# A change to a kernel

A Trainium2 kernel in raw Bass. Each change is traced through the code before it is run; then its result is given, and at the end why.

## The inputs

From the reference program:

~~~python
D_MODEL = 1024
BATCH = 1
SEQ = 256
DEPTH = 1
DEC_BATCH = 8
DEC_SEQ = 1
PAST_LEN = 2048
PAGE_SIZE = 128
D_RNN = D_MODEL
RNN_HEADS = 16
RNN_BLOCK = D_RNN // RNN_HEADS
CONV_W = 4
RG_C = 8.0
SSD_EXPAND = 2
D_INNER = SSD_EXPAND * D_MODEL
SSD_HEAD_DIM = 64
SSD_HEADS = D_INNER // SSD_HEAD_DIM
SSD_GROUPS = 4
HEADS_PER_GROUP = SSD_HEADS // SSD_GROUPS
D_STATE = 128
SSD_CONV_DIM = D_INNER + 2 * SSD_GROUPS * D_STATE
CHUNK = 128
N_EXPERTS = 32
TOP_K = 4
D_EXPERT = D_MODEL
SWIGLU_LIMIT = 7.0
SWIGLU_ALPHA = 1.702
EXPERT_BLOCK = 128
EPS = 1e-6
IN_SPLITS = (D_RNN,
             2 * D_RNN,
             2 * D_RNN + D_INNER,
             2 * D_RNN + D_INNER + SSD_CONV_DIM,
             2 * D_RNN + D_INNER + SSD_CONV_DIM + SSD_HEADS,
             2 * D_RNN + D_INNER + SSD_CONV_DIM + SSD_HEADS + D_MODEL)
N_IN = IN_SPLITS[-1] + D_MODEL
kernel_name = 'hybrid_rglru_ssd_moe_step'
~~~

The reference program's inputs, by name, type and shape:

~~~text
x_prompt: float32 [1, 256, 1024]
x_sample: float32 [8, 1, 1024]
state_lru_conv: float32 [1, 8, 3, 1024]
state_lru_h: float32 [1, 8, 1024]
state_ssd_conv: float32 [1, 8, 3, 3072]
state_ssd: float32 [1, 8, 32, 64, 128]
norm_mix: float32 [1, 1024]
w_in: float32 [1, 1024, 9248]
conv_lru_w: float32 [1, 4, 1024]
conv_lru_b: float32 [1, 1024]
w_rg: float32 [1, 16, 64, 64]
b_rg: float32 [1, 16, 64]
w_ig: float32 [1, 16, 64, 64]
b_ig: float32 [1, 16, 64]
lam: float32 [1, 1024]
w_proj_a: float32 [1, 1024, 1024]
conv_ssd_w: float32 [1, 4, 3072]
conv_ssd_b: float32 [1, 3072]
dt_bias: float32 [1, 32]
a_log: float32 [1, 32]
d_skip: float32 [1, 32]
ssd_norm: float32 [1, 2048]
w_proj_b: float32 [1, 2048, 1024]
w_out: float32 [1, 1024, 1024]
norm_ffn: float32 [1, 1024]
w_router: float32 [1, 1024, 32]
b_router: float32 [1, 32]
w_gate_up: float32 [1, 32, 1024, 2048]
b_gate_up: float32 [1, 32, 2048]
w_down: float32 [1, 32, 1024, 1024]
b_down: float32 [1, 32, 1024]
norm_final: float32 [1024]
~~~

## The kernel

This version passes the check below. Parts that the changes do not touch are left out, as marked.

~~~python
from contextlib import ExitStack
import concourse.bass as bass
from concourse import mybir
from concourse.alu_op_type import AluOpType as ALU
ACT = mybir.ActivationFunctionType
F32 = mybir.dt.float32
U32 = mybir.dt.uint32
I32 = mybir.dt.int32
AXX = mybir.AxisListType.X
P = 128
D = 1024
KT = D // P
TP = 256
TS = 8
NT = TP + TS
# ... lines 16 to 22 left out
E, TOPK, SLOTS = 32, 4, 64
MAXP = -(-NT // SLOTS)
EPS = 1e-6
# ... lines 26 to 28 left out
NCONV = 32
GATE, Z, GA, GB, NPLAIN = 0, 8, 24, 32, 40
# ... lines 31 to 36 left out
BIG = 4 * SLOT
HALF = BIG // 2
# ... lines 39 to 46 left out
def build(nc, a):
    with ExitStack() as ctx:
        def sb(name, shape, dt=F32):
            return ctx.enter_context(nc.sbuf_tensor(name, shape, dt))
        def sem(name):
            return ctx.enter_context(nc.semaphore(name))
        ring = sb("ring", [P, NSLOT * SLOT])
        pc_t = sb("plain_conv", [P, (NPLAIN + NCONV) * NT])
        plain_t, conv_t = pc_t[:, 0:NPLAIN * NT], pc_t[:, NPLAIN * NT:(NPLAIN + NCONV) * NT]
        xT_t = sb("xT", [P, KT * NT])
        exn_t = sb("exn", [P, SLOT + KT * NT])
        ex_t, xnT_t = exn_t[:, 0:SLOT], exn_t[:, SLOT:SLOT + KT * NT]
        ident = sb("ident", [P, P])
        ones = sb("ones", [P, P])
        before = sb("before", [P, P])
# ... lines 62 to 71 left out
        xT, xnT = (v[:, :].rearrange("p (k n) -> p k n", n=NT) for v in (xT_t, xnT_t))
# ... lines 73 to 130 left out
        bc = [v.rearrange("p (b w n) -> p b w n", b=4, w=2) for v in (conv_t[:, BT * NT:BT * NT + 1024], arena(7168, 1024))]
# ... lines 132 to 136 left out
        u_tok = [exn_t[:, D * t:D * t + D] for t in range(2)]
# ... lines 138 to 148 left out
        xt = plain_t[:, 0:D].rearrange("p (k s) -> p k s", k=KT)
        ht_last = plain_t[:, 0:512].rearrange("p (c s) -> p c s", c=4)
        y_out = plain_t[:, D:2 * D]
        bias_rows = plain_t[:, D:2 * D]
        n_final = conv_t[:, 0:D]
# ... lines 154 to 159 stand in the diff
                size = 1
                for n in shape:
                    size *= n
# ... lines 163 to 172 left out
        scratch = scratch_in(plain_t[:, 2 * D:LOW], LOW - 2 * D)
        one_of = scratch(E + 2)
        slot_of = scratch(3, E + 2)
        top = scratch(3, 8)
        scratch = scratch_in(conv_t[:, BIG:NCONV * NT], NCONV * NT - BIG)
        mark, gates_e = scratch(3, E), scratch(3, E)
        most, passes_f, passes = scratch(1), scratch(1), scratch(1).bitcast(I32)
        scratch = scratch_in(exn_t[:, 4096:4160], 64)
        steps_f, rstd_u, gate_sum, ssq_p = scratch(MAXP), scratch(3), scratch(3), scratch(3)
        ssq, ssq_h = scratch(3), scratch(3, 2)
        pg = rstd_t[:, 0:3 * P].rearrange("p (t w s) -> p t w s", t=3, w=2)
        pgt = rstd_t[:, 3 * P:3 * P + NT]
# ... lines 185 to 187 left out
        eps_col = small[:, 712:713]
        y_rms = rstd[:, 0, :]
        ROWS = (P, P, TS)
# ... lines 191 to 194 left out
        ps = [ctx.enter_context(nc.psum_tensor(f"bank{i}", [P, 512], F32)) for i in range(8)]
# ... lines 196 to 208 left out
        index = {name: n for n, (name, _) in enumerate(uses)}
        assert len(index) == len(uses)
        nth = {name: sum(w == who for _, w in uses[:index[name]]) for name, who in uses}
        def bank(name):
            return ps[2 + index[name] % 6]
        filled, emptied = sem("psum_filled"), {"v": sem("psum_emptied_by_dve"), "s": sem("psum_emptied_by_act")}
        def open_bank(name):
            if index[name] >= 6:
                prev, who = uses[index[name] - 6]
                nc.tensor.wait_ge(emptied[who], nth[prev] + 1)
            return bank(name)
        def take_bank(eng, name):
            eng.wait_ge(filled, index[name] + 1)
            return bank(name)
        names = """a_ready y_half y_half_copied left_scaled out_left ac_stored acc2_emptied acc_emptied acc_ready bc_stored bias_loaded router_set branch_gated down_bias_loaded cdec_exp
            cdec_ready comb_emptied comb_filled conv_done conv_step da_exp dec_exp dec_in diag_ready
            dskip_loaded dskip_spread dt_exp dt_z ex_set fin_filled final_loaded fs_stored0 fs_stored1
            g1_ready ga_ready gated_ready gates_exp gates_in gates_loaded gates_set copy_ready u1_ready h_ready
            ha_ready heads_loaded hist_loaded hist_stored hl_stored ht_filled ht_ready ident_set lam_abs lam_exp
# ... lines 228 to 234 stand in the diff
        st_loaded, st_stored = [sem(f"st_loaded{i}") for i in range(4)], [sem(f"st_stored{i}") for i in range(4)]
        place = [(2, 1), (0, 1), (1, 1), (0, 2), (2, 2), (3, 1), (1, 2), (0, 3)]
        m_spread, c_spread = [sem(f"m_spread{i}") for i in range(2)], [sem(f"c_spread{i}") for i in range(2)]
        x_loaded = [sem(f"x_loaded{t}") for t in range(3)]
        bc_landed = [sem(f"bc_landed{i}") for i in range(2)]
        p_comb = [ps[6], ps[7], ps[4], ps[5]]
        p_u = [[ps[2], ps[6]], [ps[3], ps[7]], [ps[4], ps[5]]]
# ... lines 242 to 248 stand in the diff
        unit_landed = [sem(f"unit_landed{i}") for i in range(PLACES)]
        half_landed = [sem(f"half_landed{i}") for i in range(PLACES)]
        columns_landed = [sem(f"columns_landed{i}") for i in range(2)]
# ... lines 252 to 259 left out
        def mm(out, w, x, start, stop):
            return nc.tensor.matmul(out, w, x, start=start, stop=stop)
        block = ctx.enter_context(nc.Block())
        @block.sync
        def _(sp):
# ... lines 265 to 312 left out
            def load_columns(j, c, n, h, landed):
                dst = unit[n][:, HALF:BIG].rearrange("p (s n) -> p s n", s=4)
                sp.dma_start(dst[:, :, 512 * h:512 * h + 512], unit_of(j, c)[:, 4:8, 512 * h:512 * h + 512]).then_inc(landed, 16)
            for w, k in ((a["w_proj_a"], KT), (a["w_proj_b"], 2 * KT), (a["w_out"], KT)):
                width = SLOT // k
                wv = w[0].rearrange("(k p) c -> p k c", p=P)
                for c in range(D // width):
# ... lines 320 to 325 left out
                    if k == 2 * KT and c == 4:
                        sp.wait_ge(S["ysum_ready"], GROUPS + 1)
                        sp.wait_ge(S["yz_ready"], GROUPS + 1)
                        sp.wait_ge(filled, index["gb3"] + 1)
# ... lines 330 to 342 left out
            def load_pair(p, m, q, first=0, split=(), final=False):
# ... lines 344 to 358 left out
                if final:
# ... lines 360 to 362 left out
            def load_pairs(p):
# ... lines 364 to 370 left out
                load_pair(p, PAIRS // PLACES, 0, final=True)
            load_pairs(0)
            sp.wait_ge(S["passes_ready"], 1)
            n_passes = sp.value_load(passes[TS - 1:TS, 0:1], min_val=1, max_val=MAXP)
            with sp.If(n_passes > 1):
                with sp.Fori(1, n_passes) as p:
# ... lines 377 to 380 left out
                    load_half(0, 3, 3, 1, half_landed[3])
                    for h in range(2):
                        load_half(0, 4, 4, h, half_landed[4] if h else unit_landed[4])
# ... lines 384 to 395 stand in the diff
            nc.gpsimd.memset(ones[:, :], 1.0)
            link(nc.gpsimd.memset(ident[:, :], 0.0))
            nc.gpsimd.affine_select(out=ident[:, :], in_=ident[:, :], compare_op=ALU.not_equal, fill=1.0,
                                    base=0, pattern=[[-1, P]], channel_multiplier=1).then_inc(S["ident_set"], 1)
            nc.gpsimd.memset(cmask[:, :], 0.0)
            link(nc.gpsimd.memset(before[:, :], 1.0))
            nc.gpsimd.affine_select(out=cmask[:, :], in_=cmask[:, :], compare_op=ALU.is_ge, fill=NEG,
                                    base=0, pattern=[[1, P]], channel_multiplier=-1)
            nc.gpsimd.affine_select(out=before[:, :], in_=before[:, :], compare_op=ALU.is_gt, fill=0.0,
# ... lines 405 to 407 left out
            nc.gpsimd.iota(e_no[:, :], pattern=[[1, E]], base=0, channel_multiplier=0,
# ... lines 409 to 420 left out
            def outer_product(i):
                nc.gpsimd.tensor_tensor(outer[0], bc[0][:, i, 0].unsqueeze(1).to_broadcast([P, 16, NS]),
                                        x_s[:, :, i].unsqueeze(2).to_broadcast([P, 16, NS]), ALU.mult).then_inc(S["outer_ready"], 1)
            pool.wait_ge(S["diag_ready"], 1)
            nc.gpsimd.dma_start(ac_dram[:, :], acT[:, 0:TP]).then_inc(S["ac_stored"], 16)
            pool.wait_ge(S["silu_done"], 2)
            nc.gpsimd.dma_start(x_dram.rearrange("(t q) b -> q t b", q=P), conv[:, XS:XS + 16, TP:NT]).then_inc(S["xs_out"], 16)
            pool.wait_ge(S["xs_out"], 16)
            nc.gpsimd.dma_start(x_s, x_dram.rearrange("(r l) b -> r l b", r=P)).then_inc(S["xs_back"], 16)
            def spread(dst, c, g, landed):
                nc.gpsimd.dma_start(dst, ac_dram[HPG * g:HPG * g + HPG, CHUNK * c:CHUNK * c + CHUNK].unsqueeze(0)
                                    .to_broadcast([P, HPG, CHUNK])).then_inc(landed, 16)
            def load_bc(half):
                for g in range(GROUPS):
                    src = bc_dram[4 * half:4 * half + 4, :].rearrange("b (w g n) -> g b w n", w=2, g=GROUPS)[g]
                    nc.gpsimd.dma_start(bc[half][32 * g:32 * g + 32], src.unsqueeze(0).to_broadcast([32, 4, 2, NS])).then_inc(bc_landed[half], 16)
            def spread_m(i):
                spread(m_dec[i % 2], i // GROUPS, i % GROUPS, m_spread[i % 2])
# ... lines 439 to 441 left out
            pool.wait_ge(filled, index["ho"] + 1)
            pool.wait_ge(S["conv_done"], 2)
            spread_m(0)
            pool.wait_ge(S["bc_stored"], 16)
            load_bc(0)
            pool.wait_ge(S["smp_ready"], 1)
            pool.wait_ge(bc_landed[0], 64)
# ... lines 449 to 461 stand in the diff
                pool.wait_ge(filled, index[f"y{(i - 2) // GROUPS}{(i - 2) % GROUPS}"] + 1)
                spread_m(i)
                if i == 3:
# ... lines 465 to 475 left out
            pool.wait_ge(filled, index["y13"] + 1)
# ... lines 477 to 490 left out
            for t in range(2):
                pool.wait_ge(S["left_scaled"], t + 1)
                pool.wait_ge(S["rstd_ready"], 4 + t)
                nc.gpsimd.tensor_scalar(rows_out[t][:, 0:512], rows_out[t][:, 0:512], ssq[:, t:t + 1], None, ALU.mult).then_inc(S["out_left"], 1)
        @block.scalar
        def _(act):
# ... lines 497 to 508 left out
            nc.scalar.activation(x_sq[1], x_rows[:, 1, :], ACT.Square, accum_out=ssq0[:, 1:2]).then_inc(S["sq0_ready"], 1)
            def take_x(ks):
                for k in ks:
                    b = take_bank(act, f"x{k}")
                    nc.scalar.copy(xT[:, k, :], b[:, 0:NT]).then_inc(emptied["s"], 1)
            take_x(range(2))
            act.wait_ge(S["x_var"], 1)
            nc.scalar.activation(rms0, rms0, ACT.Sqrt).then_inc(S["rms_ready"], 1)
            take_x(range(2, KT))
            def take_tiles(first, end):
                for t in range(first, end):
                    act.wait_ge(S["acc_ready"], t + 1)
                    if t < NCONV:
                        nc.scalar.copy(cin[:, t, HIST:HIST + TP], ps[t % 2][:, 0:TP])
                        nc.scalar.copy(cin[:, t, S_IN:S_IN + TS], ps[t % 2][:, TP:NT]).then_inc(S["acc_emptied"], 1)
                    elif t < NCONV + NPLAIN:
                        to = t - NCONV if t < 56 else (t - 56 + GB if t < 64 else t - 64 + GA)
                        nc.scalar.copy(plain[:, to, :], ps[t % 2][:, 0:NT]).then_inc(S["acc_emptied"], 1)
                    else:
                        nc.scalar.copy(xnT[:, t - NCONV - NPLAIN, :], ps[t % 2][:, 0:NT]).then_inc(S["acc_emptied"], 1)
            take_tiles(0, 4)
            act.wait_ge(S["lam_abs"], 1)
            nc.scalar.activation(lt[1], lt[1], ACT.Exp, scale=-1.0).then_inc(S["lam_exp"], 1)
# ... lines 532 to 535 left out
            nc.scalar.activation(dtw[1], dtw[1], ACT.Exp, scale=-1.0).then_inc(S["dt_exp"], 1)
# ... lines 537 to 545 left out
            nc.scalar.copy(ho_cols.rearrange("p q r t -> p q t r"),
                           cin[:, :, TP:TP + HIST + TS].rearrange("p (q t) r -> p q t r", q=4)).then_inc(S["copy_ready"], 1)
            act.wait_ge(S["silu_done"], 3)
            nc.scalar.copy(bc_cols.rearrange("p b t -> p t b"), conv[:, BT:BT + 2 * GROUPS, TP:NT]).then_inc(S["copy_ready"], 1)
# ... lines 550 to 576 left out
            for t in range(KT):
                b = take_bank(act, f"rg{t}")
                nc.scalar.activation(lru[0][:, t, :], b[:, 0:NT], ACT.Sigmoid, bias=b_rg[:, t:t + 1]).then_inc(emptied["s"], 1)
                b = take_bank(act, f"ig{t}")
                nc.scalar.activation(lru[1][:, t, :], b[:, 0:NT], ACT.Sigmoid, bias=b_ig[:, t:t + 1]).then_inc(emptied["s"], 1)
# ... lines 582 to 598 left out
            for h in range(2):
                half = lru[0][:, 4 * h:4 * h + 4, :]
                nc.scalar.activation(half, half, ACT.Sqrt).then_inc(S["sqrt_done"], 1)
# ... lines 602 to 605 left out
            nc.scalar.copy(hl_cols.rearrange("p r t -> p t r"), conv[:, LX:LX + KT, TP - 1:NT]).then_inc(S["copy_ready"], 1)
# ... lines 607 to 654 left out
            act.wait_ge(filled, index["y13"] + 1)
# ... lines 656 to 671 left out
            def square_gated(tiles, cols, n):
                act.wait_ge(S["yz_ready"], n)
                nc.scalar.activation(plain[:, Z + tiles[0]:Z + tiles[1], cols], yT[:, tiles[0]:tiles[1], cols], ACT.Square).then_inc(S["ysq_ready"], 1)
# ... lines 675 to 683 left out
            nc.scalar.activation(y_rms, b[:, 0:NT], ACT.Sqrt, bias=eps_col, scale=4.0 / 2048).then_inc(emptied["s"], 1)
# ... lines 685 to 688 left out
            act.dma_start(b_router, a["b_router"].to_broadcast([P, E])).then_inc(S["router_loaded"], 16)
            for n in range(4):
                act.dma_start(bias_rows[E * n:E * n + E, :], a["b_gate_up"][0][:, D * (n % 2):D * (n % 2) + D]).then_inc(S["bias_loaded"], 16)
# ... lines 692 to 695 left out
            act.wait_ge(S["router_set"], 1)
            act.dma_start(y_out[0:E, :], a["b_down"][0]).then_inc(S["down_bias_loaded"], 16)
            def square_u(t, h):
                act.wait_ge(S["u_filled"], 3 * h + t + 1)
                nc.scalar.activation(u_junk[t][h][0:ROWS[t], :], p_u[t][h][0:ROWS[t], :], ACT.Square,
                                     accum_out=ssq_h[0:ROWS[t], t, h:h + 1]).then_inc(S["usq_ready"], 1)
            def root_u(t):
                act.wait_ge(S["part_ready"], t + 1)
                act.wait_ge(S["usq_ready"], 4 + t)
                nc.scalar.activation(ssq[0:ROWS[t], t:t + 1], ssq_h[0:ROWS[t], t, 1:2], ACT.Sqrt, bias=ssq_p[0:ROWS[t], t:t + 1],
                                     scale=1.0 / D).then_inc(S["urms_ready"], 1)
# ... lines 707 to 711 left out
            for h in range(2):
                for t, n in enumerate(ROWS):
                    act.wait_ge(S["rstd_ready"], t + 1)
                    scaled = u_tok[t][0:n, 512 * h:512 * h + 512] if t < 2 else us[32 * h:32 * h + n, :]
                    nc.scalar.activation(scaled.rearrange("n (s p) -> n s p", s=4),
                                         p_u[t][h][0:n, :].rearrange("n (p s) -> n s p", s=4), ACT.Copy,
                                         scale=rstd_u[0:n, t:t + 1]).then_inc(S["u_taken"], 1)
# ... lines 719 to 723 left out
            def squash(m, gate):
                act.wait_ge(S["g1_ready"], m + 1)
                nc.scalar.activation(h_act, gate, ACT.Sigmoid, scale=1.702).then_inc(S["sg_ready"], 1)
# ... lines 727 to 735 left out
            act.wait_ge(S["comb_emptied"], 2)
            act.wait_ge(S["down_bias_loaded"], 16)
            nc.scalar.copy(y_out[:, 0:1], y_out[:, 0:1]).then_inc(S["y_copied"], 1)
            act.wait_ge(S["passes_ready"], 1)
            n_passes = act.value_load(passes[TS - 1:TS, 0:1], min_val=1, max_val=MAXP)
            def take_pair(p, j, final=False, first=False):
                i = PAIRS * p + j
                if first:
                    with act.If(p < 1):
                        act.wait_ge(S["pg_filled"], 1)
                        nc.scalar.copy(pgt[0:E, :], p_pg[0:E, 0:NT]).then_inc(S["pgt_ready"], 1)
# ... lines 747 to 749 left out
                nc.scalar.copy(pgt, p_pg[:, 0:NT]).then_inc(S["pgt_ready"], 1)
                squash(2 * i + 1, g_last if final else p_gu[1][0][:, :])
                if final:
                    take_hidden(2 * i + 1, ht_last, p_ht_last)
                    nc.scalar.activation(rstd_u[:, 0:1], ones[:, 0:1], ACT.Sqrt)
                    act.wait_ge(S["y_half"], p + 1)
                    nc.scalar.copy(y_out[:, 0:512], p_y_last[0][:, :]).then_inc(S["y_half_copied"], 1)
                    return
                def take_y(x):
                    act.wait_ge(S["w_used"], 2 * UNITS * i + 10 + 2 * x)
                    for h in range(2):
                        ins = nc.scalar.copy(y_out[SLOTS * x:SLOTS * x + SLOTS, 512 * h:512 * h + 512], p_y[x][SLOTS * h:SLOTS * h + SLOTS, :])
# ... lines 762 to 767 left out
            with act.Fori(0, n_passes) as p:
# ... lines 769 to 772 left out
                    take_pair(p, j)
                with act.Fori(0, (PAIRS - 4) // 4) as q:
                    for n in range(4):
# ... lines 776 to 800 stand in the diff
            def turn(out, src, k):
                return nc.tensor.transpose(out, src, ident[0:k, 0:k])
            def keep_clock(n):
                for _ in range(n):
                    mm(ps[1][:, 0:P], ident[:, :], ident[:, :], True, True)
# ... lines 806 to 808 left out
            def turn_x(ks):
                for k in ks:
                    b = open_bank(f"x{k}")
                    for t, n in enumerate(ROWS):
                        ins = turn(b[:, P * t:P * t + n], x_rows[0:n, t, P * k:P * k + P], n)
                    ins.then_inc(filled, 1)
# ... lines 815 to 818 left out
            turn(b[:, 128:224], rows_b[0:96, :], 96).then_inc(filled, 1)
            turn_x((4, 5))
            b = open_bank("rs0")
            for t, n in enumerate(ROWS):
                pe.wait_ge(S["x_diag"], t + 1)
                ins = mm(b[:, P * t:P * t + n], ones[0:n, :], x_diag[0:n, t, 0:n], True, True)
            ins.then_inc(filled, 1)
# ... lines 826 to 850 left out
            for n in range(8):
# ... lines 852 to 855 left out
                if n % 4 == 3:
                    ins.then_inc(filled, 1)
# ... lines 858 to 860 left out
            turn(b[:, 64:80], rows_c[0:16, :], 16).then_inc(filled, 1)
# ... lines 862 to 868 left out
            ins.then_inc(filled, 1)
# ... lines 870 to 874 left out
            mm(b[:, 128:192], ones[0:HEADS, :], diag, True, True).then_inc(filled, 1)
# ... lines 876 to 880 left out
            ins.then_inc(filled, 1)
            pe.wait_ge(S["silu_done"], 3)
            for c in range(2):
                for g in range(GROUPS):
# ... lines 885 to 887 left out
                    ins.then_inc(filled, 1)
            for c in range(2):
# ... lines 890 to 892 left out
                ins.then_inc(filled, 1)
            for c in range(2):
# ... lines 895 to 898 left out
                ins.then_inc(filled, 1)
# ... lines 900 to 903 left out
            mm(b[:, TS:2 * TS], w, acT[:, TP:NT], True, True).then_inc(filled, 1)
            b = open_bank("bc")
            turn(b[0:TS * 2 * GROUPS, 0:NS], bc_cols.rearrange("p b t -> p (b t)"), P).then_inc(filled, 1)
# ... lines 907 to 909 left out
            def lru_gates(ts):
                for t in ts:
                    for w, n in enumerate(("rg", "ig")):
# ... lines 913 to 916 left out
                        ins.then_inc(filled, 1)
# ... lines 918 to 922 left out
            for g in range(GROUPS):
# ... lines 924 to 926 left out
                mm(b[:, :], b_tok[:, 0, g, :], xw[g % 2][:, 0].rearrange("p h q -> p (h q)"), True, True).then_inc(filled, 1)
# ... lines 928 to 932 left out
                ins.then_inc(filled, 1)
            pe.wait_ge(S["copy_ready"], 5)
            b = open_bank("hl")
            turn(b[0:KT * (1 + TS), 0:P], hl_cols.rearrange("p r t -> p (r t)"), P).then_inc(filled, 1)
            def ssd(c):
                for g in range(GROUPS):
# ... lines 939 to 950 left out
                    ins.then_inc(filled, 1)
# ... lines 952 to 979 left out
            ins.then_inc(filled, 1)
            project(9, KT, lambda k: plain[:, GATE + k, :], 0, 5, 7)
            pe.wait_ge(S["yr_ready"], 1)
            for g in range(GROUPS):
                b = open_bank(f"gb{g}")
                mm(b[:, 0:NT], ones[32 * g:32 * g + 1, :], y_rms[32 * g:32 * g + 1, :], True, True).then_inc(filled, 1)
# ... lines 986 to 998 left out
            def keep_busy(bank, n):
                for _ in range(n):
                    mm(bank[:, P:P + MAXP * SLOTS], ident[:, :], slot_no[:, 0:MAXP * SLOTS], True, True)
            pe.wait_ge(emptied["s"], sum(w == "s" for _, w in uses))
            pe.wait_ge(emptied["v"], sum(w == "v" for _, w in uses))
            for t in range(KT):
                project(12, KT, lambda k: plain[:, GA + k, :], 16, t, t + 1, ready=lambda k: (S["merged_ready"], k + 1))
                if t == 5:
                    pe.wait_ge(S["acc2_emptied"], KT + 4)
                    pe.wait_ge(S["router_set"], 2)
# ... lines 1009 to 1016 left out
            logits_of(range(4, KT)).then_inc(S["parts_filled"], 1)
            turn_u(1, 1, [3])
            pe.wait_ge(S["parts_taken"], 1)
            for t, n in enumerate(ROWS):
                ins = mm(p_logits[0:n, E * t:E * t + E], parts[:, P * t:P * t + n], one_of[:, 0:E], True, True)
            ins.then_inc(S["logits_filled"], 1)
            turn_u(2, 1, range(4))
            keep_busy(p_rank0, 2)
            pe.wait_ge(S["mark_ready"], 1)
            mm(p_rank0[:, 0:E], before[:, :], mark[:, 0, :], True, True).then_inc(S["rank0_filled"], 1)
# ... lines 1027 to 1033 stand in the diff
            mm(p_rank12[0:TS, E:2 * E], before[0:TS, 0:TS], mark[0:TS, 2, :], False, True).then_inc(S["rank12_filled"], 1)
            def gather(bank, ks, ts=range(3), ends=None):
                ends = ks[-1] if ends is None else ends
                for t in ts:
                    for k in ks:
                        out = bank[:, P * (k % 4):P * (k % 4) + P]
                        if t < 2:
                            ins = mm(out, u_tok[t][:, P * k:P * k + P], pick[:, t].rearrange("p w s -> p (w s)"), t == 0 and k == ks[0], False)
                        else:
                            rows = slice(32 * (k // 4), 32 * (k // 4) + TS)
                            ins = mm(out, us[rows, P * (k % 4):P * (k % 4) + P], pick[rows, t].rearrange("p w s -> p (w s)"), False, k == ends)
# ... lines 1045 to 1055 left out
            for t in range(3):
                pe.wait_ge(S["pick0_ready"], t + 1)
# ... lines 1058 to 1061 left out
            n_passes = pe.value_load(passes[TS - 1:TS, 0:1], min_val=1, max_val=MAXP)
            pe.wait_ge(S["bias_loaded"], 80)
            pe.wait_ge(S["u_taken"], 6)
            def turn_hidden(m, bank=p_ht):
                pe.wait_ge(S["ha_ready"], m + 1)
                cols = h_act.rearrange("p (q t) -> p t q", t=4)
                for c in range(4):
                    ins = turn(bank[:, P * c:P * c + P], cols[:, c, :], P)
                ins.then_inc(S["ht_filled"], 1)
            def combine(i, c):
                if c == 0 or c >= 4:
# ... lines 1073 to 1084 stand in the diff
                    n = (q + c) % PLACES
                    pe.wait_ge(unit_landed[n], 16 * (LAPS[n] * p + UNITS * m + q + (q + c) // PLACES + 1))
                    return unit[n]
                def half_arrived(slot, nth):
                    pe.wait_ge(half_landed[slot], 16 * (HALVES[slot] * p + nth))
                def second_half(c):
# ... lines 1091 to 1093 left out
                    if final and c == 3:
                        half_arrived(3, HALVES[3])
                def bias(x):
                    for n in range(4):
                        ins = mm(p_gu[x][n % 2][SLOTS * (n // 2):SLOTS * (n // 2) + SLOTS, :],
                           pick_e[E * n:E * n + E, x, :], e_bias[E * n:E * n + E, :], not (first and x == 0), False)
                    return ins
                def gate_up(x, k):
# ... lines 1102 to 1105 left out
                    cols = w[:, 2 * D * row:2 * D * row + 2 * D].rearrange("p (b q g t) -> p b g q t", b=2, g=2, t=4)
                    for n in range(4):
                        ins = mm(p_gu[x][n // 2][SLOTS * (n % 2):SLOTS * (n % 2) + SLOTS, :].rearrange("s (q t) -> s q t", t=4),
# ... lines 1109 to 1131 left out
                def columns_of(half):
                    def landed_of(x):
                        pe.wait_ge(columns_landed[half], 32 * p + 32)
# ... lines 1135 to 1141 left out
                pe.wait_ge(S["pick_e_ready"], i + 1)
                if first:
                    pe.wait_ge(S["early_taken"], p + 1)
                else:
                    pe.wait_ge(S["xt_left"], i + 1)
                    pe.wait_ge(S["xt_right"], i + 1)
                    bias(0)
                for k in range(KT):
                    if first and k == 2:
                        pe.wait_ge(S["xt_left"], i + 1)
                    if first and k == 4:
                        bias(0)
# ... lines 1154 to 1157 left out
                    if first and k == 3:
                        with pe.If(p < 1):
                            pe.wait_ge(S["gates_set"], 3)
                            for t, n in enumerate(ROWS):
                                ins = turn(p_pg[0:E, P * t:P * t + n], gates_e[0:n, t, :], n)
# ... lines 1163 to 1172 stand in the diff
                for k in range(KT):
                    gate_up(1, k)
                    if first and k == 3:
                        combine_all()
                    if k == (4 if first else 3):
                        pe.wait_ge(S["comb_emptied"], KT * i + KT + 2)
                        turn_hidden(2 * i)
                        pe.wait_ge(S["pg_ready"], i + 1)
                        for t, n in enumerate(ROWS):
# ... lines 1182 to 1184 left out
                if not final:
                    if first:
                        down(0, range(6))
                        turn_hidden(2 * i + 1)
# ... lines 1189 to 1191 left out
                    else:
# ... lines 1193 to 1195 left out
                        turn_hidden(2 * i + 1)
                    gather(p_xt[1], RIGHT, range(2))
                    gather_samples(p_xt)
# ... lines 1199 to 1221 stand in the diff
                    pe.wait_ge(S["pick_ready"], PAIRS * p)
                    pe.wait_ge(S["y_copied"], PAIRS * p + 1)
                    gather(p_early, range(2)).then_inc(S["early_filled"], 1)
                    gather_second()
                pair(p, 0, 0, first=True)
                for q in range(1, PLACES):
                    pair(p, 0, q)
                with pe.Fori(1, PAIRS // PLACES) as m:
# ... lines 1230 to 1235 stand in the diff
            V = nc.vector
            def done(name, ins):
                ins.then_inc(S[name], 1)
            V.memset(cin[:, :, 0:HIST], 0.0)
            done("ssq0_set", V.memset(ssq0, 1.0))
            V.memset(eps_col, EPS)
# ... lines 1242 to 1248 left out
            done("x_var", V.tensor_scalar(rms0, ssq0, 1.0 / D, EPS, ALU.mult, ALU.add))
            dve.wait_ge(S["rms_ready"], 1)
            link(V.reciprocal(rms0, rms0))
            for t in range(3):
                done("x_diag", V.tensor_scalar(x_diag[:, t, :], ident[:, :], rms0[:, t:t + 1], None, ALU.mult))
# ... lines 1254 to 1300 left out
            def convolve(t):
                dve.wait_ge(S["acc_emptied"], t + 1)
                o = conv[:, t, 0:TP]
                V.tensor_scalar(o, cin[:, t, 0:TP], cvec[:, 0, t:t + 1], cvec[:, 4, t:t + 1], ALU.mult, ALU.add).then_inc(S["conv_step"], 1)
# ... lines 1305 to 1362 left out
            dve.wait_ge(filled, index["ho"] + 1)
            for c in range(2):
                for g in range(GROUPS):
                    b = take_bank(dve, f"xs{c}{g}")
                    hs = slice(HPG * g, HPG * g + HPG)
                    V.tensor_tensor(xd[:, c, hs, :], b[:, :].rearrange("p (h q) -> p h q", q=HD),
                                    tok[:, c, hs].unsqueeze(2).to_broadcast([P, HPG, HD]), ALU.mult).then_inc(emptied["v"], 1)
# ... lines 1370 to 1393 left out
            for h in range(2):
                dve.wait_ge(S["sqrt_done"], h + 1)
                half = lru[0][:, 4 * h:4 * h + 4, :]
# ... lines 1397 to 1402 left out
            def weigh(g):
                hs = slice(HPG * g, HPG * g + HPG)
                if g > 1:
                    dve.wait_ge(filled, index[f"fs{g - 2}"] + 1)
# ... lines 1407 to 1493 left out
            for t in range(KT):
                dve.wait_ge(S["acc_ready"], 80 + t + 1)
                V.tensor_tensor(plain[:, GB + t, :], plain[:, GB + t, :], ps[t % 2][:, 0:NT], ALU.mult).then_inc(S["acc2_emptied"], 1)
# ... lines 1497 to 1515 left out
                done("pick_e_ready", V.tensor_copy(pick_e, one_of[:, bass.ds(2 * j, 2)].unsqueeze(2).to_broadcast([P, 2, SLOTS])))
# ... lines 1517 to 1525 left out
            done("router_set", V.tensor_tensor(w_router, w_router, n_ffn.unsqueeze(2).to_broadcast([P, KT, E]), ALU.mult))
# ... lines 1527 to 1534 left out
            for t in range(KT):
                dve.wait_ge(S["acc_ready"], 88 + t + 1)
                V.tensor_tensor(xT[:, t, :], xT[:, t, :], ps[t % 2][:, 0:NT], ALU.add).then_inc(S["acc2_emptied"], 1)
                if t == KT - 2:
                    for w, n in enumerate(ROWS):
                        dve.wait_ge(S["usq_ready"], w + 1)
                        done("part_ready", V.tensor_scalar(ssq_p[0:n, w:w + 1], ssq_h[0:n, w, 0:1], 1.0 / D, EPS, ALU.mult, ALU.add))
            def token_logits(t):
                n = ROWS[t]
                dve.wait_ge(S["urms_ready"], t + 1)
                done("rstd_ready", V.reciprocal(rstd_u[0:n, t:t + 1], ssq[0:n, t:t + 1]))
                dve.wait_ge(S["rstd_ready"], t + 1)
# ... lines 1547 to 1558 left out
                done("pick0_ready", V.tensor_tensor(pick[:, t], slot_no[:, 0:SLOTS].unsqueeze(1).to_broadcast([P, 2, SLOTS]),
                                                    slot_of[:, t, 0:2].unsqueeze(2).to_broadcast([P, 2, SLOTS]), ALU.is_equal))
            dve.wait_ge(S["parts_filled"], 1)
            done("parts_taken", V.tensor_copy(parts, p_parts[:, 0:NT]))
# ... lines 1563 to 1601 left out
                done("comb_emptied", V.tensor_tensor(xT[:, c, :], xT[:, c, :], p_comb[c % 4][:, 0:NT], ALU.add))
            def swiglu(i, x, last=False):
# ... lines 1604 to 1607 left out
                V.tensor_scalar(u_last if last else up, up, 7.0, -7.0, ALU.min, ALU.max).then_inc(S["u1_ready"], 1)
                dve.wait_ge(S["g1_ready"], m + 1)
                dve.wait_ge(S["u1_ready"], m + 1)
# ... lines 1611 to 1620 left out
            n_passes = dve.value_load(passes[TS - 1:TS, 0:1], min_val=1, max_val=MAXP)
            with dve.Fori(0, n_passes) as p:
                def work(j, final=False, first=False):
                    i = PAIRS * p + j
                    dve.wait_ge(S["pg_filled"], i + 1)
                    done("pg_ready", V.tensor_tensor(pg, pick, gates_e[:, :, bass.ds(2 * j, 2)].unsqueeze(3).to_broadcast([P, 3, 2, SLOTS]), ALU.mult))
                    dve.wait_ge(S["xt_filled"], 2 * i + 2)
                    dve.wait_ge(S["pg_ready"], i + 1)
                    pick_tokens(p + 1 if final else p, 0 if final else j + 1)
                    if first:
                        swiglu(i, 0)
                    for c in range(KT):
                        accumulate(i, c)
# ... lines 1634 to 1639 stand in the diff
                        done("y_copied", V.tensor_copy(y_out[:, 512:D], p_y_last[1][:, :]))
                        return
                    take_left(i + 1, p_xt[0])
# ... lines 1643 to 1646 left out
                for j in range(1, 3):
                    work(j)
                with dve.Fori(0, (PAIRS - 4) // 4) as q:
# ... lines 1650 to 1669 stand in the diff
        'w_gate_up', 'b_gate_up', 'w_down', 'b_down', 'norm_final']
_CONV = 3072
_OUTS = [(1, TP, D), (TS, 1, D), (1, 1, HIST, D), (1, 1, D), (1, 1, HIST, _CONV), (1, 1, HEADS, HD, NS),
         (1, TS, HIST, D), (1, TS, D), (1, TS, HIST, _CONV), (1, TS, HEADS, HD, NS)]
def kernel(**inputs):
# ... lines 1675 to 1684 left out
    for i, shape in enumerate(_OUTS):
# ... lines 1686 to 1689 left out
~~~

## The check

Each version is built for the chip and then run in the instruction-level simulator with its race detector on. The run must end, and the outputs must be finite and agree with the reference within bounds. A version can fail by a data race, a semaphore race, a deadlock, NaN or inf, wrong values, a read of memory that it has not written, or a refusal by the build. The simulator fills memory that was never written with NaN and refuses most reads of bytes that still belong to an earlier tile. The race detector takes semaphore waits and drains, with what follows from them, as order. Queue order serves between TensorE's matmuls and transposes, except in the row-tile case below; on another engine it does not order a compute instruction's write after an earlier compute instruction's read, whatever the distance. It also counts as data races, when nothing orders them, two engines on one PSUM bank and 32-partition quadrant, reads included; two matmuls from different row tiles of one tiling mode into one bank and quadrant; and two Pool instructions in which different Q7 cores both read or both write the same 16 partitions, the cores being counted from each operand's start partition. A wait on an engine's compute instruction covers its earlier compute instructions. Most reads of SBUF or PSUM bytes last written under another tensor's name are refused, padding included.

## Change 1, to the kernel above

~~~diff
--- before.py
+++ after.py
@@ -154,6 +154,9 @@
         squares = conv_t[:, D:4 * D].rearrange("p (t d) -> p t d", t=3)
         g_last, u_last = conv_t[:, D:D + 512], conv_t[:, D + 512:2 * D]
         rows_out = [u_tok[0], u_tok[1], plain_t[:, 0:D]]
+        QUARTER = D // 4
+        n_final_s, rows_s, squares_s = [conv_t[:, 4 * D + QUARTER * n:4 * D + QUARTER * n + QUARTER] for n in range(3)]
+        same_row = before
         def scratch_in(view, end):
             at = [0]
             def scratch(*shape):
@@ -228,7 +231,7 @@
             m_ready mark_ready merged_ready out_ready outer_ready passes_ready pg_filled pg_ready pgt_ready
             pick_e_ready pick_ready rms_ready router_loaded sg_ready silu_done smp_ready sqrt_done
             sq0_ready ssq0_set st_done u_ready u_filled u_taken usq_ready part_ready urms_ready rstd_ready second_used ug_ready vec_loaded vec_set w_used wdec_exp wdec_in logits_filled rank0_filled rank12_filled early_filled early_taken
-            pick0_ready last_left parts_filled parts_taken
+            pick0_ready total_filled parts_filled parts_taken
             x_var x_diag xs_back xs_out xn_ready xt_filled xt_left xt_right xw_ready y_copied y_final y_step y_stored ys_back ys_out
             ysq_ready ysum_ready ypair_ready yr_ready yz_ready z_silu""".split()
         S = {name: sem(name) for name in names}
@@ -242,7 +245,7 @@
         u_junk = [[v[:, 512 * h:512 * h + 512] for h in range(2)] for v in rows_out]
         p_parts, p_logits, p_rank0, p_rank12, p_early = ps[5], ps[0], ps[1], ps[2], ps[0]
         p_first, p_xt, p_y, p_ht, p_pg = ps[3:5], ps[0:2], ps[4:6], ps[6], ps[7]
-        p_rows = [ps[4:6], [ps[7], ps[2]], [ps[3], ps[6]]]
+        p_rows, p_sample, p_total = [ps[4:6], [ps[7], ps[2]]], ps[3], ps[6]
         p_y_last, p_ht_last = ps[0:2], ps[1]
         p_gu = [ps[0:2], ps[2:4]]
         landed = [sem(f"stream_landed{i}") for i in range(4)]
@@ -384,12 +387,17 @@
                     load_pairs(p)
             sp.wait_ge(S["second_used"], n_passes)
             sp.dma_start(n_final, a["norm_final"].rearrange("(o d) -> o d", o=1).to_broadcast([P, D])).then_inc(S["final_loaded"], 16)
-            for t in range(3):
+            for g in range(4):
+                sp.dma_start(n_final_s[32 * g:32 * g + TS, :], a["norm_final"][QUARTER * g:QUARTER * g + QUARTER].rearrange("(o d) -> o d", o=1)
+                             .to_broadcast([TS, QUARTER])).then_inc(S["final_loaded"], 16)
+            for t in range(2):
                 sp.wait_ge(S["out_ready"], t + 1)
-                sp.wait_ge(*((S["out_left"], t + 1) if t < 2 else (S["last_left"], 1)))
-                dst = a["out_1"][:, 0, :] if t == 2 else a["out_0"][0, P * t:P * t + P, :]
-                sp.dma_start(dst, rows_out[t][0:ROWS[t], :]).then_inc(S["y_stored"], 16)
-            sp.wait_ge(S["y_stored"], 48)
+                sp.wait_ge(S["out_left"], t + 1)
+                sp.dma_start(a["out_0"][0, P * t:P * t + P, :], rows_out[t]).then_inc(S["y_stored"], 16)
+            sp.wait_ge(S["out_ready"], 3)
+            for g in range(4):
+                sp.dma_start(a["out_1"][:, 0, QUARTER * g:QUARTER * g + QUARTER], rows_s[32 * g:32 * g + TS, :]).then_inc(S["y_stored"], 16)
+            sp.wait_ge(S["y_stored"], 96)
         @block.gpsimd
         def _(pool):
             link = linker(pool, pool_step)
@@ -449,13 +457,12 @@
             outer_product(0)
             pool.wait_ge(filled, index["ig7"] + 1)
             load_state(0)
+            pool.wait_ge(filled, index["fs2"] + 1)
+            spread_m(1)
             pool.wait_ge(filled, index["hl"] + 1)
             pool.wait_ge(S["gated_ready"], 1)
             load_state(1)
             spread_c(0)
-            pool.wait_ge(filled, index["fs2"] + 1)
-            spread_m(1)
-            pool.wait_ge(filled, index["fs3"] + 1)
             spread_c(1)
             store_state(0)
             for i in range(2, 2 * GROUPS):
@@ -776,25 +783,24 @@
                         take_pair(p, 4 * q + 3 + n)
                 take_pair(p, PAIRS - 1, final=True)
             def square_rows(t, h):
-                n = ROWS[t]
-                act.wait_ge(S["fin_filled"], 6 * n_passes + (3 * h + t))
-                nc.scalar.activation(squares[0:n, t, 512 * h:512 * h + 512], p_rows[t][h][0:n, :],
-                                     ACT.Square, accum_out=ssq_h[0:n, t, h:h + 1]).then_inc(S["usq_ready"], 1)
+                act.wait_ge(S["fin_filled"], 5 * n_passes + 3 * h + t)
+                nc.scalar.activation(squares[:, t, 512 * h:512 * h + 512], p_rows[t][h][:, :],
+                                     ACT.Square, accum_out=ssq_h[:, t, h:h + 1]).then_inc(S["usq_ready"], 1)
             def root_rows(t):
-                n = ROWS[t]
                 act.wait_ge(S["part_ready"], 4 + t)
                 act.wait_ge(S["usq_ready"], 10 + t)
-                nc.scalar.activation(ssq[0:n, t:t + 1], ssq_h[0:n, t, 1:2], ACT.Sqrt, bias=ssq_p[0:n, t:t + 1],
+                nc.scalar.activation(ssq[:, t:t + 1], ssq_h[:, t, 1:2], ACT.Sqrt, bias=ssq_p[:, t:t + 1],
                                      scale=1.0 / D).then_inc(S["urms_ready"], 1)
-            for t in range(3):
+            for t in range(2):
                 square_rows(t, 0)
-            for t in range(3):
+            act.wait_ge(S["fin_filled"], 5 * n_passes + 2)
+            nc.scalar.activation(squares_s, p_sample[:, 0:QUARTER], ACT.Square,
+                                 accum_out=ssq_h[:, 2, 0:1]).then_inc(S["usq_ready"], 1)
+            for t in range(2):
                 square_rows(t, 1)
                 root_rows(t)
-            act.wait_ge(S["rstd_ready"], 6)
-            act.wait_ge(S["left_scaled"], 3)
-            nc.scalar.activation(rows_out[2][0:TS, 0:512], rows_out[2][0:TS, 0:512], ACT.Copy,
-                                 scale=ssq[0:TS, 2:3]).then_inc(S["last_left"], 1)
+            act.wait_ge(S["total_filled"], 1)
+            nc.scalar.activation(ssq[:, 2:3], p_total[:, 0:1], ACT.Sqrt, bias=eps_col, scale=1.0 / D).then_inc(S["urms_ready"], 1)
         @block.tensor
         def _(pe):
             pe.wait_ge(S["ident_set"], 1)
@@ -1027,7 +1033,7 @@
             pe.wait_ge(S["u_taken"], 2)
             keep_busy(p_first[0], 2)
             pe.wait_ge(S["mark_ready"], 2)
-            mm(p_rank12[:, 0:E], ones[:, :], mark[:, 0, :], True, False).then_inc(S["fin_filled"], 5)
+            mm(p_rank12[:, 0:E], ones[:, :], mark[:, 0, :], True, False).then_inc(S["fin_filled"], 4)
             mm(p_rank12[:, 0:E], before[:, :], mark[:, 1, :], False, True)
             mm(p_rank12[0:TS, E:2 * E], ones[:, 0:TS], mark[:, 0, :], True, False)
             mm(p_rank12[0:TS, E:2 * E], ones[:, 0:TS], mark[:, 1, :], False, False)
@@ -1073,12 +1079,18 @@
                     pe.wait_ge(S["comb_emptied"], KT * i + (c - 1 if c else 2))
                 mm(p_comb[c % 4][:, 0:NT], y_out[:, P * c:P * c + P], pgt, True, True).then_inc(S["comb_filled"], 1)
             def turn_rest(t, h):
-                n = ROWS[t]
                 for c in range(4):
-                    mm(p_rows[t][h][0:n, P * c:P * c + P], xT[:, 4 * h + c, P * t:P * t + n], ident[:, :], c == 0, False)
+                    mm(p_rows[t][h][:, P * c:P * c + P], xT[:, 4 * h + c, P * t:P * t + P], ident[:, :], c == 0, False)
+            def turn_samples():
+                for c in range(2):
+                    for g in range(4):
+                        mm(p_sample[32 * g:32 * g + TS, P * c:P * c + P], xT[:, 2 * g + c, TP:NT], ident[:, :], c == 0, False)
             def add_last(t, h):
-                n = ROWS[t]
-                mm(p_rows[t][h][0:n, :], pgt[:, P * t:P * t + n], y_out[:, 512 * h:512 * h + 512], False, True).then_inc(S["fin_filled"], 1)
+                mm(p_rows[t][h][:, :], pgt[:, P * t:P * t + P], y_out[:, 512 * h:512 * h + 512], False, True).then_inc(S["fin_filled"], 1)
+            def add_samples():
+                for g in range(4):
+                    ins = mm(p_sample[32 * g:32 * g + TS, 0:QUARTER], pgt[:, TP:NT], y_out[:, QUARTER * g:QUARTER * g + QUARTER], False, True)
+                ins.then_inc(S["fin_filled"], 1)
             def pair(p, m, q, final=False, first=False):
                 i = PAIRS * p + PLACES * m + q
                 def arrived(c):
@@ -1163,10 +1175,6 @@
                             ins.then_inc(S["pg_filled"], 1)
                     if k == 3 and not first:
                         combine_all()
-                if final:
-                    pe.wait_ge(S["comb_emptied"], KT * i + KT + 2)
-                    for half in range(2):
-                        turn_rest(0, half)
                 ins = bias(1)
                 if final:
                     ins.then_inc(S["second_used"], 1)
@@ -1199,23 +1207,25 @@
                     pe.wait_ge(S["ht_ready"], 2 * i + 2)
                     down(1, range(KT))
                     return
+                for half in range(2):
+                    turn_rest(0, half)
                 pe.wait_ge(S["pgt_ready"], i + 2)
                 turn_rest(1, 0)
+                turn_hidden(2 * i + 1, p_ht_last)
                 pe.wait_ge(S["g1_ready"], 2 * i + 2)
                 turn_rest(1, 1)
-                pe.wait_ge(S["u1_ready"], 2 * i + 2)
-                turn_rest(2, 0)
-                turn_hidden(2 * i + 1, p_ht_last)
-                turn_rest(2, 1)
+                pe.wait_ge(S["pick_e_ready"], i + 2)
+                turn_samples()
                 pe.wait_ge(S["ht_ready"], 2 * i + 2)
                 down_both(range(4), range(2), lambda x: arrived(4 + x))
                 down_both(range(4, KT), [0], columns_of(0)).then_inc(S["y_half"], 1)
                 down_both(range(4, KT), [1], columns_of(1)).then_inc(S["w_used"], 4)
                 pe.wait_ge(S["y_half_copied"], p + 1)
-                for t in range(3):
+                for t in range(2):
                     add_last(t, 0)
                 pe.wait_ge(S["y_copied"], i + 2)
-                for t in range(3):
+                add_samples()
+                for t in range(2):
                     add_last(t, 1)
             with pe.Fori(0, n_passes) as p:
                 with pe.If(p > 0):
@@ -1230,6 +1240,9 @@
                     for q in range(PLACES):
                         pair(p, m, q)
                 pair(p, PAIRS // PLACES, 0, final=True)
+            pe.wait_ge(S["router_set"], 3)
+            pe.wait_ge(S["usq_ready"], 9)
+            mm(p_total[:, 0:1], same_row[:, :], ssq_h[:, 2, 0:1], True, True).then_inc(S["total_filled"], 1)
         @block.vector
         def _(dve):
             link = linker(dve, dve_step)
@@ -1634,6 +1647,8 @@
                     if not first:
                         swiglu(i, 0)
                     swiglu(i, 1, final)
+                    if final:
+                        V.memset(p_sample[:, 0:QUARTER], 0.0)
                     pick_experts(0 if final else j + 1)
                     if final:
                         dve.wait_ge(S["w_used"], 2 * UNITS * i + 2 * UNITS)
@@ -1650,20 +1665,23 @@
                     for n in range(4):
                         work(4 * q + 3 + n)
                 work(PAIRS - 1, True)
-            def scale_rows(n_done, t):
-                n = ROWS[t]
-                dve.wait_ge(S["urms_ready"], 4 + n_done)
-                done("rstd_ready", V.reciprocal(ssq[0:n, t:t + 1], ssq[0:n, t:t + 1]))
-                dve.wait_ge(S["rstd_ready"], 4 + n_done)
-                done("out_ready", V.scalar_tensor_tensor(out=rows_out[t][0:n, 512:D], in0=p_rows[t][1][0:n, :], scalar=ssq[0:n, t:t + 1],
-                                                         in1=n_final[0:n, 512:D], op0=ALU.mult, op1=ALU.mult))
-            dve.wait_ge(S["final_loaded"], 16)
-            for t, n in enumerate(ROWS):
+            def scale_rows(t):
+                dve.wait_ge(S["urms_ready"], 4 + t)
+                done("rstd_ready", V.reciprocal(ssq[:, t:t + 1], ssq[:, t:t + 1]))
+                dve.wait_ge(S["rstd_ready"], 4 + t)
+            done("router_set", V.tensor_copy(same_row.rearrange("p (g e) -> p g e", g=4), one_of[:, 0:E].unsqueeze(1).to_broadcast([P, 4, E])))
+            dve.wait_ge(S["final_loaded"], 80)
+            for t in range(2):
                 dve.wait_ge(S["usq_ready"], 7 + t)
-                done("part_ready", V.tensor_scalar(ssq_p[0:n, t:t + 1], ssq_h[0:n, t, 0:1], 1.0 / D, EPS, ALU.mult, ALU.add))
-                done("left_scaled", V.tensor_tensor(rows_out[t][0:n, 0:512], p_rows[t][0][0:n, :], n_final[0:n, 0:512], ALU.mult))
-            for t in range(3):
-                scale_rows(t, t)
+                done("part_ready", V.tensor_scalar(ssq_p[:, t:t + 1], ssq_h[:, t, 0:1], 1.0 / D, EPS, ALU.mult, ALU.add))
+                done("left_scaled", V.tensor_tensor(rows_out[t][:, 0:512], p_rows[t][0][:, :], n_final[:, 0:512], ALU.mult))
+            for t in range(2):
+                scale_rows(t)
+                done("out_ready", V.scalar_tensor_tensor(out=rows_out[t][:, 512:D], in0=p_rows[t][1][:, :], scalar=ssq[:, t:t + 1],
+                                                         in1=n_final[:, 512:D], op0=ALU.mult, op1=ALU.mult))
+            scale_rows(2)
+            done("out_ready", V.scalar_tensor_tensor(out=rows_s[0:96 + TS, :], in0=p_sample[0:96 + TS, 0:QUARTER], scalar=ssq[0:96 + TS, 2:3],
+                                                     in1=n_final_s[0:96 + TS, :], op0=ALU.mult, op1=ALU.mult))
 _INS = ['x_prompt', 'x_sample', 'state_lru_conv', 'state_lru_h', 'state_ssd_conv', 'state_ssd', 'norm_mix', 'w_in',
         'conv_lru_w', 'conv_lru_b', 'w_rg', 'b_rg', 'w_ig', 'b_ig', 'lam', 'w_proj_a', 'conv_ssd_w', 'conv_ssd_b',
         'dt_bias', 'a_log', 'd_skip', 'ssd_norm', 'w_proj_b', 'w_out', 'norm_ffn', 'w_router', 'b_router',
~~~

### Trace

1. Hunks, in order.
- Views: `n_final_s, rows_s, squares_s` are `conv_t` columns 4096-4351, 4352-4607 and 4608-4863. `same_row = before`.
- Names: `last_left` goes, `total_filled` comes.
- Banks: `p_rows` keeps t=0,1; `p_sample` = ps[3], `p_total` = ps[6].
- Sync: four quarter loads of `norm_final` on `final_loaded`; two prompt stores and four sample stores, final wait 96.
- Pool: `spread_m(1)` moves ahead of the `hl` wait; the `fs3` wait goes.
- Scalar: `fin_filled` base 5 per pass, one sample square, one root from `p_total`.
- Tensor: seed 5 becomes 4; `turn_samples`, `add_samples`; `turn_rest(0, …)` moves later; closing matmul into `p_total`.
- Vector: memset of `p_sample` in the final pair; `same_row` copy with `router_set`; new tail.

2. `fin_filled` counts. Seed 4, then per pass (0,0), (1,0), samples, (0,1), (1,1) = 5. Before the last of n passes: 4+5(n-1) = 5n-1. The increments reach 5n, 5n+1, 5n+2, 5n+3, 5n+4. The waits are `5 * n_passes + 3 * h + t` = 5n, 5n+1, 5n+3, 5n+4, and 5n+2 for samples. All match, for n=1 (5..9) as for n=5 (25..29).

3. Other tail counts. `usq_ready` is 6 after `square_u`; then 7, 8, 9 (samples), 10, 11. Vector waits 7+t, `root_rows` 10+t, PE 9: right. `part_ready` 3, then 4, 5. `urms_ready` 3, then 4, 5, 6, and `scale_rows(2)` waits 6. `rstd_ready` reaches 4, 5, 6; Pool waits 4+t. `left_scaled` and `out_left` stop at 2, `out_ready` at 3. `final_loaded` is 16+64 = 80; `y_stored` is 32+64 = 96. Only totals are waited on the DMA semaphores shared by several transfers, except that the two `out_0` stores and the rest merely accumulate.

4. `router_set`: one increment is printed before, and PE waits for 2 before the logits. A second is in left-out lines. With exactly two, the new increment is the third, as `pe.wait_ge(S["router_set"], 3)` needs. No printed line shows more.

5. Could the memset hit a live bank 3? In the final pair ps[3] is `p_gu[1][1]`, the `up` read by `V.tensor_scalar(u_last if last else up, up, …)`. Vector queue order does not cover a write after that read, but `swiglu` itself has `dve.wait_ge(S["u1_ready"], m + 1)`, on that very read, before the memset. Gate_up(1) had to finish before the read. PE next writes ps[3] in `turn_samples`, after `pe.wait_ge(S["pick_e_ready"], i + 2)`. The pair start waits i+1, and the final `pick_experts` supplies the next one, after the memset in Vector order, so the wait covers it. The fill is 4-byte, legal in PSUM.
Does `pick_experts` wait on later PE work? Its operand `pick_e` is last read by `bias(1)`, issued earlier, so no cycle is visible.

6. Accumulation in ps[3]. `turn_samples` runs c=0 over g=0..3 with start, then c=1 without. The Trainium skill's PSUM page gives the zero region as the bank times the quadrants written, so the start at partition 32 leaves quadrant 0's bits alone. At c=1 columns 128-255 have clear bits and are overwritten; `add_samples` then finds all 256 set and adds. Contraction is 128 throughout, so there is one row tile; outputs start at 0, 32, 64, 96. Rows 8-31 of each quadrant hold memset zeros, data untouched. Feature map: tile 2g+c is column 256g+128c, matching `QUARTER * g`.

7. Moved `turn_rest(0, half)` into ps[4], ps[5]. Its removed wait `comb_emptied >= KT*i+KT+2` still stands at k==3 of the second gate_up loop, earlier on PE. That section writes ps[6] and ps[7], not 4 or 5. `turn_rest(1,0)` into ps[7] follows `pgt_ready`, `turn_rest(1,1)` into ps[2] follows `g1_ready`. `turn_hidden(2*i+1, p_ht_last)` into ps[1] waits `ha_ready >= 2i+2`, which comes after Vector's first swiglu freed ps[1]. That hidden result needs only gate_up(1), already issued, so there is no cycle. `add_samples` waits for both halves through `y_copied`.

8. New columns of `conv_t`. With six units a pair (`2 * UNITS * i + 10 + 2 * x`) and `n = (q + c) % PLACES`, the final pair uses places 0..4 and then 0 again for c=5, PLACES being 5. The passing code puts `n_final` into `conv_t` while c=2..5 are still needed, so `conv_t` fits only place 1, spent by `gate_up(0, k)`. `second_used`, on `bias(1)`, comes after those reads. Could `load_columns` use the upper half of place 1? Its call is left out; `arrived(4+x)` puts those units in places 4 and 0. ACT and Vector writes there are later still, through `fin_filled` and `final_loaded`.
Rows 8-31 of `n_final_s` are read by the 104-row instruction without being loaded. They hold old weights of the same tensor, finite, multiplied by zero sums; those rows are not stored.

9. `same_row`. `one_of[:, 0:E]` sums four 32-row groups of `parts` in the logits matmul, so it is 1 where p mod 32 equals e. Four copies give a matrix that totals equal residues over four quadrants, already spread to all of them. It lies in `plain_t` from 2D on, outside `y_out`, and `pick_e` reads it until the end. `before` was last read by PE in the rank matmuls, far ahead of Vector's `w_used` wait. The written `before` has the same tensor name. `same_row.rearrange` acts on a tensor handle, which the language provides for.

10. `p_total` in ps[6]: earlier ACT reads of hidden tiles precede `usq_ready` 9, and Vector's combine reads precede `comb_emptied`. Moving `ssq_h[:, 2, 0:1]` is written on all 128 partitions by the sample square's accumulator, with PE waiting on it. Dead rows give sqrt(EPS), nonzero, so the reciprocal is finite. `eps_col` was set on all partitions; whether anything reuses that column is left out.

11. Bank sharing in the tail. Vector reads ps[4], ps[7] after `usq_ready` 7+t, ps[5], ps[2] after `urms_ready`, ps[3] after `urms_ready` 6, which follows ACT's read of ps[3]. No overlap. Does ACT block? `total_filled` needs usq 9 and `router_set`, both without ACT's later work.

12. Pool. On PE the four `fs` banks precede `hl`, and `filled` climbs in that order, so the `hl` wait covers `fs3` for `spread_c(1)`. `spread_m(1)` keeps its `fs2` wait. It no longer follows `hl` and `gated_ready`; the bytes of `m_dec[1]` are left out, but the wait kept is the one written for that buffer. `fs2` was already passed before `hl`, so no new deadlock arises.

13. Weighing. No printed line gives a fault. The riskiest access is the memset of ps[3] and its reuse; it closes at `u1_ready` before and `pick_e_ready` i+2 after. Remaining risk lies in left-out layouts: `m_dec[1]`, the columns' place and the `router_set` total. A pass is forecast.

Verdict before the run: it passes the check (chance of passing: 77 in 100).

### Result

The version passed the check. It also gave the right result on a Trainium2 chip.

## Why change 1 passed

A near version failed with a data race:

~~~text
PsumBankConflict: PSUM bank conflict (core 0): PE WRITE(bank6) and the earlier PE WRITE(bank6) both use PSUM bank 6, partitions 0-31, and nothing orders them: the earlier instruction is PE instruction #3559 and engine PE is only synchronized with PE instructions through #3556. PSUM collision: two Tensor Engine matmuls from different row tiles (stationary operands at SBUF partitions 0 and 32, tiling mode 32x128) write the same PSUM bank quadrant (partitions 0-127 and 0-127) without ordering. The PE array runs different row tiles of one tiling mode concurrently; on trn2 this is NRT error 1004 (PSUM_COLLISION) at 4 or more fp32 columns per matmul and silently wrong sums at 1-2 columns.
[cut]
~~~

From that version to this one:

~~~diff
--- before.py
+++ after.py
@@ -795,6 +795,6 @@
                 square_rows(t, 0)
             act.wait_ge(S["fin_filled"], 5 * n_passes + 2)
-            nc.scalar.activation(squares_s[0:96 + TS, :], p_sample[0:96 + TS, 0:QUARTER], ACT.Square,
-                                 accum_out=ssq_h[0:96 + TS, 2, 0:1]).then_inc(S["usq_ready"], 1)
+            nc.scalar.activation(squares_s, p_sample[:, 0:QUARTER], ACT.Square,
+                                 accum_out=ssq_h[:, 2, 0:1]).then_inc(S["usq_ready"], 1)
             for t in range(2):
                 square_rows(t, 1)
@@ -1215,5 +1215,5 @@
                 pe.wait_ge(S["g1_ready"], 2 * i + 2)
                 turn_rest(1, 1)
-                pe.wait_ge(S["u1_ready"], 2 * i + 2)
+                pe.wait_ge(S["pick_e_ready"], i + 2)
                 turn_samples()
                 pe.wait_ge(S["ht_ready"], 2 * i + 2)
@@ -1243,7 +1243,5 @@
             pe.wait_ge(S["router_set"], 3)
             pe.wait_ge(S["usq_ready"], 9)
-            for g in range(4):
-                ins = mm(p_total[:, 0:1], same_row[32 * g:32 * g + TS, :], ssq_h[32 * g:32 * g + TS, 2, 0:1], g == 0, g == 3)
-            ins.then_inc(S["total_filled"], 1)
+            mm(p_total[:, 0:1], same_row[:, :], ssq_h[:, 2, 0:1], True, True).then_inc(S["total_filled"], 1)
         @block.vector
         def _(dve):
@@ -1650,4 +1648,6 @@
                         swiglu(i, 0)
                     swiglu(i, 1, final)
+                    if final:
+                        V.memset(p_sample[:, 0:QUARTER], 0.0)
                     pick_experts(0 if final else j + 1)
                     if final:
~~~

The place most easily broken is the sum of the four sample quarters into `p_total`, bank 6. The line that keeps it right is `mm(p_total[:, 0:1], same_row[:, :], ssq_h[:, 2, 0:1], True, True)`: one matmul with all 128 rows, so a single row tile writes the bank.

The near version issued four matmuls from `same_row[32 * g:32 * g + TS, :]`, all into the same column. The message reports stationary operands at partitions 0 and 32 writing bank 6; by those partitions the pair is likely g=0 and g=1. The deciding rule, in the message and in the Trainium skill's PSUM page alike, is that different row tiles of one tiling mode may not write one bank and quadrant unordered. On a chip a one-column output would mean silently wrong sums (that version there: not run).

The wide matmul needs finite statistics in rows 8-31 of each quadrant. `V.memset(p_sample[:, 0:QUARTER], 0.0)` zeroes them, the square now covers all partitions, and `pe.wait_ge(S["pick_e_ready"], i + 2)` puts `turn_samples` after the memset, since the final `pick_experts` follows it on Vector. The old `u1_ready` wait would not have ordered the memset.

The trace in hindsight. The forecast was right, though step 7 is loose at its end: `y_copied` covers only the second half of `y_out`, and the first half comes through the earlier `y_half_copied` wait on PE. Steps 5 and 10 decided most: the memset lies between the `u1_ready` wait and `pick_e_ready` i+2, and `ssq_h` is written on all 128 partitions. The row-tile question was put only to bank 3, in step 6 ("one row tile"); for `p_total` step 10 never stated it, though the near version failed there.

Recounted: `fin_filled` is 5n-1 before the last pass's tail; loads total 80, stores 96.

Step 4 (`router_set` count), 8 (place 1), 9 (the pattern of `one_of`), 10 (`eps_col`) and 12 (`m_dec[1]`) rested on left-out lines. The pass settles these in the simulator, and the chip's right result supports the values.

To carry over. When partial sums at partitions 0, 32, 64 and 96 are added into one PSUM bank by matmul, check whether short stationary operands make different row tiles; if one full-height matmul replaces them, check who writes the idle rows and which wait orders that write.
